# A change to a kernel

A Trainium2 kernel in Tile for eight cores. Each change is traced through the code before it is run; then its result is given, and at the end why.

## The inputs

From the reference program:

~~~python
D_MODEL = 1024
BATCH = 1
SEQ = 512
DEPTH = 1
N_META = 16
N_HEADS = 16
N_KV_HEADS = 4
HEAD_DIM = 64
Q_GROUP = N_HEADS // N_KV_HEADS
WINDOW = 128
BLOCK = 128
SSM_WIDTH = D_MODEL // 2
SSM_GROUP_CH = 16
SSM_GROUPS = SSM_WIDTH // SSM_GROUP_CH
SSM_STATE = 64
N_DIR = 2
DT_MIN = 1e-3
DT_MAX = 1e-1
D_FF = 2816
EPS = 1e-6
NEG = -1e30
ATTN_Q = N_HEADS * HEAD_DIM
ATTN_KV = N_KV_HEADS * HEAD_DIM
SPLITS = [ATTN_Q, ATTN_Q + ATTN_KV, ATTN_Q + 2 * ATTN_KV,
          ATTN_Q + 2 * ATTN_KV + SSM_WIDTH,
          ATTN_Q + 2 * ATTN_KV + SSM_WIDTH + D_MODEL]
IN_COLS = ATTN_Q + 2 * ATTN_KV + SSM_WIDTH + 2 * D_MODEL
kernel_name = "hybrid_s5_swa_macaron_encoder"
~~~

The reference program's inputs, by name, type and shape, before any split over the cores:

~~~text
x: bfloat16 [1, 512, 1024]
meta_tokens: bfloat16 [16, 1024]
ffn1_norm: bfloat16 [1, 1024]
ffn1_w_gate: bfloat16 [1, 1024, 2816]
ffn1_w_up: bfloat16 [1, 1024, 2816]
ffn1_w_down: bfloat16 [1, 2816, 1024]
mix_norm: bfloat16 [1, 1024]
w_in: bfloat16 [1, 1024, 4096]
ssm_lam_re: bfloat16 [1, 2, 32, 64]
ssm_lam_im: bfloat16 [1, 2, 32, 64]
ssm_log_dt: bfloat16 [1, 2, 32]
ssm_b_re: bfloat16 [1, 2, 32, 64, 16]
ssm_b_im: bfloat16 [1, 2, 32, 64, 16]
ssm_c_re: bfloat16 [1, 2, 32, 16, 64]
ssm_c_im: bfloat16 [1, 2, 32, 16, 64]
ssm_d: bfloat16 [1, 512]
ssm_w_glu: bfloat16 [1, 512, 512]
attn_sink: bfloat16 [1, 16]
w_branch_ssm: bfloat16 [1, 512, 1024]
w_branch_attn: bfloat16 [1, 1024, 1024]
w_out: bfloat16 [1, 1024, 1024]
ffn2_norm: bfloat16 [1, 1024]
ffn2_w_gate: bfloat16 [1, 1024, 2816]
ffn2_w_up: bfloat16 [1, 1024, 2816]
ffn2_w_down: bfloat16 [1, 2816, 1024]
final_norm: bfloat16 [1024]
~~~

## The kernel

This version passes the check below. Parts that the changes do not touch are left out, as marked.

~~~python
import numpy as np
from concourse import mybir
import concourse.bass as bass
AF = mybir.ActivationFunctionType
ALU = mybir.AluOpType
BF = mybir.dt.bfloat16
F32 = mybir.dt.float32
G = [list(range(8))]
ALLC = ("core_a", "core_b", "hbm")
FF = 352
FT = [(0, 128), (128, 128), (256, 96)]
EPS = 1e-6
def input_shard_spec():
    s = {}
    for n in ("ffn1", "ffn2"):
# ... lines 16 to 21 left out
    s["attn_sink"] = (None, ALLC)
    return s
def _tables():
    import ml_dtypes
    bf = ml_dtypes.bfloat16
    p = np.arange(128)
    cb = np.zeros((128, 260), np.float32)
    cb[:, 0:128] = np.eye(128)
    cb[:, 128:256] = 0.5 * np.eye(128)
    cb[:, 256] = ((p // 16) % 2 == 0)
    cb[:, 257] = ((p // 16) % 2 == 1)
# ... lines 33 to 41 stand in the diff
        cols = []
        for r in rs:
            rel = r * 64 + np.arange(64) - 128
            d = np.abs(q - rel[None, :]).astype(np.float32)
            cols.append(np.where(d <= 128, d, np.float32(1e30)))
        return np.concatenate(cols + [np.zeros((128, 17), np.float32)], 1)
    dist = np.concatenate([variant(range(0, 6)), variant(range(2, 6)), variant(range(0, 4))], 1)
    slopes = 2.0 ** (-8.0 * np.arange(1, 17) / 16)
    return cb.astype(bf), cf, dist.astype(bf), slopes.astype(np.float32)[None, :]
def kernel(tc, ins, outs):
    nc = tc.nc
    out = outs[0]
    V, S, P, T, SP = nc.vector, nc.scalar, nc.gpsimd, nc.tensor, nc.sync
    ctab, ftab, dtab, stab = _tables()
    with tc.sbuf_pool(name="sb", bufs=1) as pool, tc.psum_pool(name="ps", bufs=1) as pp:
        region = tc.manual_schedule(engines={mybir.EngineType.PE, mybir.EngineType.Activation, mybir.EngineType.Pool, mybir.EngineType.DVE})
        region.__enter__()
        cur = [pool]
        work = [None]
        def phase(nm):
# ... lines 62 to 64 left out
            if nm:
                work[0] = tc.sbuf_pool(name=nm, bufs=1, reuse_waits="tile")
                cur[0] = work[0].__enter__()
        phase("ph1")
        def sb(shape, dt, name, tag=None):
            return pool.tile(shape, dt, name=name, tag=tag or name)
        def sw(shape, dt, name, tag=None, bufs=1):
            return cur[0].tile(shape, dt, name=name, tag=tag or name, bufs=bufs)
        def psA(name, shape=(128, 512), dt=F32):
            return pp.tile(list(shape), dt, name=name, tag="A", bufs=4)
        def psB(name, shape=(128, 512), dt=F32):
            return pp.tile(list(shape), dt, name=name, tag="B", bufs=2)
        def psC(name, shape=(128, 512), dt=F32):
            return pp.tile(list(shape), dt, name=name, tag="C", bufs=2)
        pid = SP.partition_id()
        x = ins["x"][0]
        meta = ins["meta_tokens"]
        xt = {}
        xv = x.rearrange("(r h l) c -> h r l c", h=2, l=32)
        def load_x(hf):
            for rh in range(2):
                t = sw([128, 1024], BF, f"xt{hf}{rh}")
                xt[hf, rh] = t
                (S if (hf, rh) == (0, 1) else SP).dma_start(out=t[:], in_=xv[hf, 4 * rh:4 * rh + 4])
        const_b = nc.inline_tensor(ctab, name="ctab")
        const_f = nc.inline_tensor(ftab, name="ftab")
        const_d = nc.inline_tensor(dtab, name="dtab")
# ... lines 92 to 106 stand in the diff
            S.dma_start(out=rawL[4 * ri:4 * ri + 4], in_=ins[ln][0].rearrange("d g p -> g d p"))
        for d in range(2):
            S.dma_start(out=dtb[64 * d:64 * d + 64, :], in_=ins["ssm_log_dt"][0, d].partition_broadcast(64))
        g1 = sb([128, 8], BF, "g1")
        xm = sw([16, 1024], BF, "xm")
        mv = meta.rearrange("(r h) c -> h r c", h=2)
        P.dma_start(out=xm[:], in_=mv)
        P.dma_start(out=g1[:], in_=ins["ffn1_norm"][0].rearrange("(k p) -> p k", p=128))
        g1f = sb([128, 8], F32, "g1f")
        def cuts(n, k):
            e = [n * i // (2 * k) * 2 for i in range(k + 1)]
            return list(zip(e[:-1], e[1:]))
        w = {}
        def load_ffn(n, step):
# ... lines 121 to 126 left out
            for k in range(0, 8, step):
                SP.dma_start(out=wg[:, k:k + step, :], in_=gsrc[:, k:k + step, :])
            for k in range(0, 8, step):
                SP.dma_start(out=wu[:, k:k + step, :], in_=usrc[:, k:k + step, :])
        def load_down(n):
            wd = w[n][2]
            for i, (o, m) in enumerate(FT):
                for c, e in cuts(1024, 1 if n == "ffn1" else 3):
                    SP.dma_start(out=wd[0:m, i, c:e], in_=ins[n + "_w_down"][0, o:o + m, c:e])
# ... lines 136 to 140 left out
        cf = sb([128, 130], F32, "cf")
        sink = sb([128, 2], BF, "sink")
        def pool_loads():
            for ri, (cn, bn) in enumerate((("ssm_c_re", "ssm_b_re"), ("ssm_c_im", "ssm_b_im"))):
                P.dma_start(out=rawC[64 * ri:64 * ri + 64], in_=ins[cn][0].rearrange("d g c p -> (g c) d p"))
                for d in range(2):
                    P.dma_start(out=Bt[64 * d:64 * d + 64, ri], in_=ins[bn][0, d].rearrange("g p c -> p g c"))
            P.dma_start(out=dcol[:], in_=ins["ssm_d"][0].rearrange("(a q) -> q a", q=32))
            P.dma_start(out=g2[:], in_=ins["mix_norm"][0].rearrange("(k p) -> p k", p=128))
            P.dma_start(out=cf[:], in_=const_f[:, :])
            P.dma_start(out=sink[:], in_=ins["attn_sink"][0].partition_broadcast(128))
# ... lines 152 to 154 left out
        for hf in range(2):
            t = sw([33, 1024], BF, f"xo{hf}")
            SP.dma_start(out=t[0:32, :], in_=x[bass.ds(pid * 64 + 32 * hf, 32), :])
            SP.dma_start(out=t[32:33, :], in_=meta[bass.ds(pid * 2 + hf, 1), :])
            xo.append(t)
        slope = sb([128, 2], F32, "slope")
        SP.dma_start(out=slope[:], in_=const_s[0, bass.ds(pid * 2, 2)].partition_broadcast(128))
        win = ins["w_in"][0].rearrange("(k p) n -> p k n", p=128)
        wk = sb([128, 8, 128], BF, "wkv")
        SP.dma_start(out=wk[:, :, 0:64], in_=win[:, :, bass.ds((pid // 2) * 64 + 1024, 64)])
        SP.dma_start(out=wk[:, :, 64:128], in_=win[:, :, bass.ds((pid // 2) * 64 + 1280, 64)])
        wuu = sb([128, 8, 64], BF, "wuu")
        SP.dma_start(out=wuu[:], in_=win[:, :, bass.ds(pid * 64 + 1536, 64)])
        wq = sb([128, 8, 128], BF, "wq")
        SP.dma_start(out=wq[:], in_=win[:, :, bass.ds(pid * 128, 128)])
        wgt = sb([128, 8, 2048], BF, "wgt", tag="wgt")
        for k in range(8):
            for c, e in cuts(2048, 5):
                SP.dma_start(out=wgt[:, k, c:e], in_=win[:, k, 2048 + c:2048 + e])
        wglu = sb([128, 4, 512], BF, "wglu")
        src = ins["ssm_w_glu"][0].rearrange("(k p) n -> p k n", p=128)
        for k in range(4):
            SP.dma_start(out=wglu[:, k, :], in_=src[:, k, :])
        def load_sq(nm, kk):
            t = (sw if nm == "w_out" else sb)([128, kk, 1024], BF, nm)
# ... lines 180 to 184 left out
        wbs = load_sq("w_branch_ssm", 4)
        wba = load_sq("w_branch_attn", 8)
        cnt = [0]
        def copy(o, i):
            cnt[0] += 1
            if cnt[0] % 2:
                S.copy(o, i)
            else:
                V.tensor_copy(o, i)
        HX = sw([128, 2, 8, 8, 33], BF, "HX", tag="HX")
        def norm_sum(t, n, nm, use_act):
# ... lines 196 to 201 left out
            return t, n, nm, xn, ss
        def norm_rs(a):
            t, n, nm, xn, ss = a
            ms = sb([128, 1], F32, "ms" + nm)
            V.tensor_scalar(out=ms[0:n, :], in0=ss[0:n, :], scalar1=1.0 / 1024, scalar2=EPS, op0=ALU.mult, op1=ALU.add)
            rs = sb([128, 1], F32, "rs" + nm)
            P.tensor_tensor(out=rs[0:n, :], in0=ms[0:n, :], in1=mhalf[0:n, 0:1], op=ALU.pow)
            return t, n, xn, rs
        def norm_scale(a):
            t, n, xn, rs = a
            V.tensor_scalar(out=xn[0:n, :], in0=t[0:n, :], scalar1=rs[0:n, 0:1], scalar2=None, op0=ALU.mult)
            return xn
        xns = {}
        def x_tr(hf, rh):
            xn = xns[hf, rh]
            pt = psA(f"pt{hf}{rh}", (128, 8, 128), BF)
            for k in range(8):
                T.transpose(out=pt[:, k, :], in_=xn[:, 128 * k:128 * k + 128], identity=ident)
            na = 4 if hf == 0 else 8 if rh == 0 else 0
            if na:
                for k in range(na):
                    S.activation(out=HX[:, hf, k, 4 * rh:4 * rh + 4, 0:32], in_=pt[:, k, :].rearrange("p (r l) -> p r l", l=32), func=AF.Copy, scale=g1f[:, k:k + 1])
# ... lines 224 to 227 left out
        def meta_tr():
            xn = xns["m"]
            pt = psA("ptm", (128, 8, 16), BF)
            for k in range(8):
                T.transpose(out=pt[:, k, :], in_=xn[0:16, 128 * k:128 * k + 128], identity=ident[0:16, 0:16])
# ... lines 233 to 235 left out
        def gate_up(n, hf, rhs, N, hook=lambda i, ph: None):
            wg, wu, _ = w[n]
            acts = []
            for i, (o, m) in enumerate(FT):
                pg = psA(f"pg{n}{hf}{i}")
                for k in range(8):
                    T.matmul(pg[0:m, 0:N], lhsT=wg[:, k, o:o + m], rhs=rhs(k), start=(k == 0), stop=(k == 7))
                sg = pool.tile([128, 264], BF, name=f"sg{n}{hf}{i}", tag="sg", bufs=3)
                S.activation(out=sg[0:m, 0:N], in_=pg[0:m, 0:N], func=AF.Silu)
                hook(i, "g")
                pu = psA(f"pu{n}{hf}{i}")
                for k in range(8):
                    T.matmul(pu[0:m, 0:N], lhsT=wu[:, k, o:o + m], rhs=rhs(k), start=(k == 0), stop=(k == 7))
                a = pool.tile([128, 264], BF, name=f"act{n}{hf}{i}", tag="act", bufs=6)
                V.tensor_tensor(out=a[0:m, 0:N], in0=pu[0:m, 0:N], in1=sg[0:m, 0:N], op=ALU.mult)
                acts.append(a)
                hook(i, "u")
            return acts
        def ffn1_half(hf, hook):
            acts = gate_up("ffn1", hf, lambda k: HX[:, hf, k, :, :].rearrange("p r l -> p (r l)"), 264, hook)
            wd = w["ffn1"][2]
            part = sw([128, 8, 8, 33], BF, f"part{hf}", tag=f"part{hf}")
            for c in range(8):
                pd = psB(f"pd{hf}{c}")
                for i, (o, m) in enumerate(FT):
                    T.matmul(pd[:, 0:264], lhsT=wd[0:m, i, 128 * c:128 * c + 128], rhs=acts[i][0:m, 0:264], start=(i == 0), stop=(i == 2))
                (V.tensor_copy if c % 3 == 1 else S.copy)(part[:, :, c, :], pd[:, 0:264].rearrange("p (s l) -> p s l", l=33))
            recv = sw([128, 8, 264], BF, f"recv{hf}", tag=f"recv{hf}")
            with tc.collective(replica_groups=G, shared_outs=[recv[:]], sems=1) as cc:
                inc = cc.remote_dma_broadcast_einops(recv[:], part[:].rearrange("p s c l -> p s (c l)"), remote_sem=cc.sems[0], rearrange="R p S f -> S p R f")
                cc.wait_inc(cc.sems[0], inc, acquire=[recv[:]])
            return recv
        h1T = sb([128, 2, 8, 33], F32, "h1T")
        hnO = sb([128, 2, 8, 33], BF, "hnO")
        HN = []
        def rms_T(hps, L, gcol, dst, nm):
            sq = pool.tile([128, 8, 64], BF, name="sq" + nm, tag="sq", bufs=2)
            S.activation(out=sq[:, :, 0:L], in_=hps, func=AF.Square)
            hg = pool.tile([128, 8, 64], F32, name="hg" + nm, tag="hg", bufs=2)
# ... lines 275 to 286 stand in the diff
            psr = psC("psr" + nm)
            T.matmul(psr[:, 0:L], lhsT=onesf[0:L, :], rhs=dg[0:L, 0:L], start=True, stop=True)
            V.tensor_tensor(out=dst, in0=hg[:, :, 0:L], in1=psr[:, 0:L].unsqueeze(1).broadcast_to([128, 8, L]), op=ALU.mult)
        def mid_half(hf, recv):
            ph = psC(f"ph{hf}")
            for c in range(8):
                T.matmul(ph[:, 33 * c:33 * c + 33], lhsT=xo[hf][0:33, 128 * c:128 * c + 128], rhs=ident[0:33, 0:33], start=(c == 0), stop=False)
            for r in range(8):
                T.matmul(ph[:, 0:264], lhsT=halfi, rhs=recv[:, r, :], start=False, stop=(r == 7))
            hv = ph[:, 0:264].rearrange("p (c l) -> p c l", l=33)
            rms = rms_T(hv, 33, g2, hnO[:, hf, :, :], f"m{hf}")
            next(rms)
            S.copy(h1T[:, hf, :, :], hv)
            yield
            next(rms)
            yield
            next(rms, None)
            with tc.collective(replica_groups=G, shared_outs=[HN[hf][:]], sems=1) as cc:
                inc = cc.remote_dma_broadcast_einops(HN[hf][:].rearrange("p r c l -> p r (c l)"), hnO[:, hf, :, :].rearrange("p c l -> p (c l)"), remote_sem=cc.sems[0], repeat="R p f -> S p R f")
                cc.wait_inc(cc.sems[0], inc, acquire=[HN[hf][:]])
# ... lines 307 to 310 left out
        P.memset(KM[:, 16:17], 0.0)
        QT = sb([128, 8, 64], BF, "QT")
        Um = sb([128, 2, 2, 4, 33], BF, "Um")
        def proj_u(hf):
            pu = psA(f"pU{hf}")
            for gp in range(2):
                for k in range(8):
                    for s4 in range(4):
                        T.matmul(pu[32 * s4:32 * s4 + 32, 64 * gp:64 * gp + 64], lhsT=wuu[:, k, 32 * gp:32 * gp + 32],
                                 rhs=HN[hf][:, :, k, s4:32:4], start=(k == 0), stop=(k == 7), tile_position=(0, 32 * s4))
            for gp in range(2):
                for k in range(8):
                    for e in range(2):
                        s4 = 2 * e + hf
                        T.matmul(pu[32 * s4:32 * s4 + 32, 128 + 4 * gp:132 + 4 * gp], lhsT=wuu[:, k, 32 * gp:32 * gp + 32],
                                 rhs=HN[hf][:, e::2, k, 32], start=(k == 0), stop=(k == 7), tile_position=(0, 32 * s4))
            for m in range(2):
# ... lines 328 to 332 left out
                for gp in range(2):
                    o = Um[:, m, gp, :, 1:33].rearrange("p a (R h q) -> p R h q a", h=2, q=2)[:, :, hf]
                    i_ = pu[:, 64 * gp:64 * gp + 64].rearrange("p (R q a) -> p R q a", q=2, a=4)
                    if m == 0:
                        V.tensor_scalar(out=o, in0=i_, scalar1=maskf[:, m:m + 1], scalar2=None, op0=ALU.mult)
                    else:
                        S.activation(out=o, in_=i_, func=AF.Copy, scale=maskf[:, m:m + 1])
        def proj_kv(hf):
# ... lines 341 to 346 left out
            S.copy(KT[0:64, :, hs], kx[:, :, 0:32])
            S.copy(VT[64:128, :, hs], vx[:, :, 0:32])
            S.copy(KT[64:128, :, hs], kx[:, :, 0:32])
            S.copy(KM[0:64, 8 * hf:8 * hf + 8], kx[:, :, 32])
            S.copy(VMt[64:128, 8 * hf:8 * hf + 8], vx[:, :, 32])
            S.copy(KM[64:128, 8 * hf:8 * hf + 8], kx[:, :, 32])
        def proj_q(hf):
# ... lines 354 to 356 left out
            S.activation(out=QT[:, :, 32 * hf:32 * hf + 32], in_=pq[:, 0:256].rearrange("p (r l) -> p r l", l=32), func=AF.Copy, scale=-0.125)
# ... lines 358 to 368 left out
        def ssm_setup():
# ... lines 370 to 423 left out
            ch = act(neg, AF.Sin)
# ... lines 425 to 438 left out
            M = t4(2)
            V.tensor_copy(M[:, 1], LP[:, 1, 1, :])
            V.scalar_tensor_tensor(out=M[:, 0], in0=sh2, scalar=-2.0, in1=mc, op0=ALU.mult, op1=ALU.add)
            e1 = tt(csn[:], csn[:], ALU.mult, 2)
            yield 5 * D
# ... lines 444 to 447 left out
            def double(tab, m, x1, x2):
                V.tensor_tensor(out=x1[:, :, 0:m, :], in0=tab[:, :, 1:1 + m, :], in1=tab[:, 0, m:m + 1, :].unsqueeze(1).broadcast_to([128, 2, m, 4]), op=ALU.mult)
                V.tensor_tensor(out=x2[:, :, 0:m, :], in0=tab[:, :, 1:1 + m, :], in1=tab[:, 1, m:m + 1, :].unsqueeze(1).broadcast_to([128, 2, m, 4]), op=ALU.mult)
                yield
                V.tensor_tensor(out=tab[:, 0, m + 1:2 * m + 1, :], in0=x1[:, 0, 0:m, :], in1=x2[:, 1, 0:m, :], op=ALU.subtract)
                V.tensor_tensor(out=tab[:, 1, m + 1:2 * m + 1, :], in0=x1[:, 1, 0:m, :], in1=x2[:, 0, 0:m, :], op=ALU.add)
                yield
            def doubles(tab, ms, x1, x2):
                for m in ms:
                    yield from double(tab, m, x1, x2)
            lp = doubles(LP, (1, 2, 4, 8), c1t, c2t)
            f1 = tt(M[:], b2(lr), ALU.mult, 2)
            f2 = tt(M[:], b2(li), ALU.mult, 2)
            next(lp)
            FF_ = t4(2)
            V.tensor_tensor(out=FF_[:, 0], in0=f1[:, 0], in1=f2[:, 1], op=ALU.add)
            V.tensor_tensor(out=FF_[:, 1], in0=f1[:, 1], in1=f2[:, 0], op=ALU.subtract)
            next(lp)
            F = tt(FF_[:], b2(rden[:]), ALU.mult, 2)
            yield 9 * 0.1
            ph = csn
            sqp = e1
            for it in range(4):
                nx = t4(2)
                V.tensor_tensor(out=nx[:, 0], in0=sqp[:, 0], in1=sqp[:, 1], op=ALU.subtract)
                V.scalar_tensor_tensor(out=nx[:, 1], in0=ph[:, 0], scalar=2.0, in1=ph[:, 1], op0=ALU.mult, op1=ALU.mult)
                next(lp, None)
                if it < 3:
                    sqp = tt(nx[:], nx[:], ALU.mult, 2)
                next(lp, None)
                ph = nx
                yield 7 * 0.09
# ... lines 480 to 488 left out
            V.tensor_tensor(out=BB[:, 1], in0=u1[:, 1], in1=u2[:, 0], op=ALU.add)
            for _ in lp:
                pass
            yield 0.9
# ... lines 493 to 497 left out
            P.memset(LPo[:], 0.0)
            for ri in range(2):
                P.tensor_copy(LPo[0:64, ri, 0:17], LP[0:64, ri])
                P.tensor_copy(LPo[64:128, ri, 1:18], LP[64:128, ri, ::-1, :])
            for ri in range(2):
                P.tensor_copy(LBo[0:64, ri], LP[0:64, ri, 15::-1, :])
            P.tensor_copy(LBo[64:128], LP[64:128, :, 0:16, :])
            P.memset(Bz[:], 0.0)
            for g in range(4):
                o = 16 * (g % 2)
                for d in range(2):
                    pr = slice(64 * d, 64 * d + 64)
                    P.tensor_copy(Bz[pr, d, :, g, o:o + 16], BB[pr, :, g, :])
            P.memset(Dm[:], 0.0)
            P.tensor_copy(dcf[:], dcol[:])
            for gp in range(2):
                P.tensor_scalar(out=Dm[0:32, gp, 240:256], in0=cb[0:32, 260:276], scalar1=dcf[:, gp:gp + 1], scalar2=None, op0=ALU.mult)
            yy = sw([128, 2, 16, 2, 16], F32, "yy")
            LBB = sw([128, 2, 2, 4, 128], BF, "LBB")
            def lbb(E_, gp, ri, y1, y2):
                bb = lambda v: v[:, 2 * gp:2 * gp + 2, :].unsqueeze(1).broadcast_to([128, 16, 2, 16])
                lb = lambda v: v[:, :, 2 * gp:2 * gp + 2].unsqueeze(3).broadcast_to([128, 16, 2, 16])
                E_.tensor_tensor(out=y1, in0=bb(BB[:, ri]), in1=lb(LBo[:, 0]), op=ALU.mult)
                yield
                E_.tensor_tensor(out=y2, in0=bb(BB[:, 1 - ri]), in1=lb(LBo[:, 1]), op=ALU.mult)
                yield
                E_.tensor_tensor(out=LBB[:, ri, gp].rearrange("p a (s e c) -> p (a s) e c", e=2, c=16), in0=y1, in1=y2, op=ALU.subtract if ri == 0 else ALU.add)
                yield
            lbq.append(lbb(P, 1, 0, yy[:, 0], yy[:, 1]))
            lbq.append(lbb(P, 1, 1, yy[:, 0], yy[:, 1]))
            V.memset(Ej[:, 0, 0, :], 1.0)
            V.memset(Ej[:, 1, 0, :], 0.0)
            V.tensor_copy(Ej[:, 0, 1, :], ph[:, 0])
            V.tensor_scalar(out=Ej[:, 1, 1, :], in0=ph[:, 1], scalar1=cf[:, 128:129], scalar2=None, op0=ALU.mult)
# ... lines 532 to 535 left out
            yield 0.8
# ... lines 537 to 543 left out
            for ri in range(2):
                for h in range(2):
                    hs = slice(2 * h, 2 * h + 2)
                    V.tensor_tensor(out=v1[:], in0=bc(CT[:, ri, hs]), in1=bl(LPo[:, 0, :, hs]), op=ALU.mult)
                    next(ej, None)
                    yield 0.8
                    V.tensor_tensor(out=v2[:], in0=bc(CT[:, 1 - ri, hs]), in1=bl(LPo[:, 1, :, hs]), op=ALU.mult)
                    next(ej, None)
                    yield 0.8
                    V.scalar_tensor_tensor(out=CL[:, ri, hs].rearrange("p g k -> p (g k)"), in0=v1[:].rearrange("p g k c -> p (g k c)"), scalar=1.0 if ri == 0 else -1.0,
                                           in1=v2[:].rearrange("p g k c -> p (g k c)"), op0=ALU.mult, op1=ALU.subtract)
                    next(ej, None)
                    yield 0.8
            for _ in ej:
                pass
            V.tensor_copy(Pj[0:64, :, 1:33, :], Ej[0:64, :, 0:32, :])
            V.tensor_copy(Pj[64:128, :, 0:32, :], Ej[64:128, :, 1:33, :])
            yield 0.4
            for ri in range(2):
                for _ in lbb(V, 0, ri, v1[:, 0:2, 0:16, :].rearrange("p e s c -> p s e c"), v2[:, 0:2, 0:16, :].rearrange("p e s c -> p s e c")):
                    yield 0.6
            setup_done[0] = True
            for gp in range(2):
                pT = psB(f"pT{gp}")
                for s4 in range(4):
                    o = (3 - s4) * 16
                    po_ = pT[32 * s4:32 * s4 + 32, :]
                    T.matmul(po_[:, 0:448], lhsT=ident[:, 0:32], rhs=Dm[:, gp, o:o + 448], start=True, stop=False, tile_position=(0, 32 * s4))
                    for idx in range(4):
                        e, ri = idx // 2, idx % 2
                        g = 2 * gp + e
                        T.matmul(po_[:, 0:256 - o], lhsT=Bz[:, 1, ri, g, :], rhs=CL[:, ri, g, 32 + o:288], start=False, stop=False, tile_position=(0, 32 * s4))
                        T.matmul(po_[:, 240 - o:448], lhsT=Bz[:, 0, ri, g, :], rhs=CL[:, ri, g, 0:208 + o], start=False, stop=(idx == 3), tile_position=(0, 32 * s4))
                S.copy(TT[:, gp, :], pT[:, 0:448])
            yield 0.0
            for ri in range(2):
                pl = psC(f"pl{ri}", (128, 8, 128), BF)
                for i in range(8):
                    T.transpose(out=pl[:, i, :], in_=LBB[:, ri, i // 4, i % 4, :], identity=ident)
                S.copy(BL[:, ri].rearrange("p a b c -> p (a b) c"), pl[:])
# ... lines 584 to 586 left out
        def bias_setup():
# ... lines 588 to 590 left out
            P.tensor_scalar(out=sf[:], in0=sink[:], scalar1=-1.0, scalar2=None, op0=ALU.mult)
            for h in range(2):
                V.tensor_scalar(out=bias[:, h, :], in0=dist[:], scalar1=slope[:, h:h + 1], scalar2=None, op0=ALU.mult)
                for o, n, _ in VAR:
                    V.tensor_copy(bias[:, h, o + n - 1:o + n], sf[:, h:h + 1])
        def v_setup():
            pv = psA("pv", (128, 5, 64), BF)
            for b in range(4):
                T.transpose(out=pv[:, b, :], in_=VT[64:128, 2 * b:2 * b + 2, :].rearrange("p r l -> p (r l)"), identity=ident[64:128, 64:128])
            T.transpose(out=pv[0:16, 4, :], in_=VMt[64:128, :], identity=ident[64:128, 64:128])
# ... lines 601 to 607 left out
        def att_s(i):
            b, h, o, n, nr, r0 = blk(i)
            pr = slice(64 * h, 64 * h + 64)
            ps = psA(f"sc{i}")
            q = QT[pr, 2 * b:2 * b + 2, :].rearrange("p r l -> p (r l)")
            T.matmul(ps[:, 0:64 * nr], lhsT=q, rhs=KT[pr, r0:r0 + nr, :].rearrange("p r l -> p (r l)"), start=True, stop=True)
            T.matmul(ps[:, 64 * nr:n], lhsT=q, rhs=KM[pr, :], start=True, stop=True)
            at["s", i] = ps
        def att_m(i):
            b, h, o, n, nr, r0 = blk(i)
            s = cur[0].tile([128, 401], F32, name=f"s{i}", tag="s", bufs=3)
            mn = cur[0].tile([128, 1], F32, name=f"mn{i}", tag="mn", bufs=3)
            V.tensor_tensor_reduce(out=s[:, 0:n], in0=at["s", i][:, 0:n], in1=bias[:, h, o:o + n], scale=1.0, scalar=3.0e38, op0=ALU.add, op1=ALU.min, accum_out=mn[:])
            p = cur[0].tile([128, 401], BF, name=f"p{i}", tag="p", bufs=3)
            sm = cur[0].tile([128, 1], F32, name=f"sm{i}", tag="sm", bufs=3)
            S.activation(out=p[:, 0:n], in_=s[:, 0:n], func=AF.Exp, scale=-1.0, bias=mn[:], accum_out=sm[:])
            at["p", i] = p, sm
        def att_n(i):
            b, h, o, n, nr, r0 = blk(i)
            p, sm = at["p", i]
            rc = cur[0].tile([128, 1], F32, name=f"rc{i}", tag="rc", bufs=3)
            V.reciprocal(out=rc[:], in_=sm[:])
            pn = cur[0].tile([128, 400], BF, name=f"pn{i}", tag="pn", bufs=3)
            V.tensor_scalar(out=pn[:, 0:n - 1], in0=p[:, 0:n - 1], scalar1=rc[:, 0:1], scalar2=None, op0=ALU.mult)
            at["n", i] = pn
        def att_t(i):
            b, h, o, n, nr, r0 = blk(i)
            nb = nr // 2
            pn = at["n", i]
            pt = psB(f"ptp{i}", (128, 4, 128), BF)
# ... lines 638 to 644 stand in the diff
        def att_v(b):
            _, _, o, n, nr, r0 = blk(2 * b)
            nb = nr // 2
            Pt = [at["t", 2 * b], at["t", 2 * b + 1]]
            py = psC(f"py{b}")
            b0 = r0 // 2
            for j in range(nb):
                for h in range(2):
                    T.matmul(py[64 * h:64 * h + 64, 0:128], lhsT=Vk[:, b0 + j, :], rhs=Pt[h][:, j, :], start=(j == 0), stop=False, tile_position=(0, 64 * h))
            for h in range(2):
                T.matmul(py[64 * h:64 * h + 64, 0:128], lhsT=Vm[:, :], rhs=Pt[h][0:16, 3, :], start=False, stop=True, tile_position=(0, 64 * h))
            (S.copy if b % 2 else V.tensor_copy)(yT[:, 128 * b:128 * b + 128], py[:, 0:128])
        def ssm_main(res):
            pb = psC("pb")
# ... lines 659 to 663 left out
            yield
# ... lines 665 to 672 left out
            V.tensor_tensor(out=w_[:, 0], in0=t1[:, 0], in1=t2[:, 1], op=ALU.add)
# ... lines 674 to 676 left out
            V.tensor_tensor_scan(out=W[0:64, 1:264], data0=rf[0:64, 0:263], data1=wf[0:64, 0:263], initial=0.0, op0=ALU.mult, op1=ALU.add)
            V.tensor_tensor_scan(out=W[64:128, 262::-1], data0=rf[64:128, 263:0:-1], data1=wf[64:128, 263:0:-1], initial=0.0, op0=ALU.mult, op1=ALU.add)
# ... lines 679 to 683 left out
            V.tensor_tensor(out=X[:, 1], in0=t1[:, 1], in1=t2[:, 0], op=ALU.add)
            yield
            for gp in range(2):
                py = psB(f"pyS{gp}")
# ... lines 688 to 695 left out
            zz = sw([64, 512], BF, "zz")
            with tc.collective(replica_groups=G, shared_outs=[zz[:]], sems=1) as cc:
                inc = cc.remote_dma_broadcast_einops(zz[:], z[:].rearrange("p t g c -> p t (g c)"), remote_sem=cc.sems[0], rearrange="R (S q) t c -> S (q t) (R c)")
                cc.wait_inc(cc.sems[0], inc, acquire=[zz[:]])
            res.append(zz)
        tgs = sb([128, 8, 64], BF, "tgs")
        tga = sb([128, 8, 64], BF, "tga")
        def gates():
            for dst, off, nm in ((tgs, 0, "s"), (tga, 1024, "a")):
                pg = psB("pgt" + nm)
                for c in range(8):
                    for k in range(8):
                        T.matmul(pg[:, 64 * c:64 * c + 64], lhsT=wgt[:, k, off + 128 * c:off + 128 * c + 128], rhs=hnO[:, :, k, 0:32], start=(k == 0), stop=(k == 7))
                S.activation(out=dst[:].rearrange("p c l -> p (c l)"), in_=pg[:], func=AF.Tanh, scale=0.5)
        setup = ssm_setup()
        def pump(budget):
            while budget > 0 and not setup_done[0]:
                budget -= next(setup)
        def pool_step(k):
            while k and lbq:
                if next(lbq[0], 1) == 1:
                    lbq.pop(0)
                else:
                    k -= 1
        onesf = sb([64, 128], F32, "onesf")
# ... lines 721 to 726 left out
        P.tensor_copy(g1f[:], g1[:])
# ... lines 728 to 734 left out
        next(setup)
        pool_loads()
        P.memset(onesf[:], 1.0)
        P.tensor_copy(identf[:], ident[0:64, 0:64])
        tmp = {}
        def hook0(i, ph):
            if (i, ph) == (0, "u"):
                pump(0.4)
                tmp[0] = norm_sum(xt[1, 0], 128, "10", True)
                tmp[1] = norm_sum(xt[1, 1], 128, "11", True)
                pump(1.0)
                tmp[0] = norm_rs(tmp[0])
            if (i, ph) == (1, "g"):
                tmp[1] = norm_rs(tmp[1])
                xns[1, 0] = norm_scale(tmp[0])
                xns[1, 1] = norm_scale(tmp[1])
            if (i, ph) == (1, "u"):
                x_tr(1, 0)
                pump(1.0)
            if (i, ph) == (2, "u"):
                x_tr(1, 1)
        r0 = ffn1_half(0, hook0)
        pump(2.0)
        HN += [sb([128, 8, 8, 33], BF, f"HN{hf}") for hf in range(2)]
        m0 = mid_half(0, r0)
# ... lines 760 to 776 stand in the diff
        next(m1)
        pump(0.6)
# ... lines 779 to 788 stand in the diff
        Vm = sw([16, 64], BF, "Vm")
        yT = sw([128, 512], BF, "yT")
        X = sw([128, 2, 4, 33], BF, "X")
        z = sw([32, 16, 4, 16], BF, "z")
        g3 = sb([128, 8], BF, "g3")
        P.dma_start(out=g3[:], in_=ins["ffn2_norm"][0].rearrange("(k p) -> p k", p=128))
        gf = sb([128, 256], BF, "gf")
        for qd in range(4):
            P.dma_start(out=gf[32 * qd:32 * qd + 32, :], in_=ins["final_norm"][256 * qd:256 * qd + 256].partition_broadcast(32))
        bias_setup()
# ... lines 799 to 851 stand in the diff
            p2 = psB(f"p2{hc}")
            cs_ = slice(256 * hc, 256 * hc + 256)
            for c in range(4):
                for k in range(8):
                    T.matmul(p2[:, 64 * c:64 * c + 64], lhsT=wba[:, k, 512 * hc + 128 * c:512 * hc + 128 * c + 128], rhs=yr[:, k, :], start=(k == 0), stop=(k == 7))
            V.scalar_tensor_tensor(out=mB[:, cs_], in0=tga[:].rearrange("p c l -> p (c l)")[:, cs_], scalar=1.0, in1=p2[:, 0:256], op0=ALU.add, op1=ALU.mult)
            V.scalar_tensor_tensor(out=mg[:].rearrange("p c l -> p (c l)")[:, cs_], in0=mA[:, cs_], scalar=0.5, in1=mB[:, cs_], op0=ALU.mult, op1=ALU.add)
        po = psC("po")
        for c in range(8):
            for k in range(8):
                T.matmul(po[:, 64 * c:64 * c + 64], lhsT=wout[:, k, 128 * c:128 * c + 128], rhs=mg[:, k, :], start=(k == 0), stop=(k == 7))
        h2T = sb([128, 8, 64], F32, "h2T")
        for hf in range(2):
            V.scalar_tensor_tensor(out=h2T[:, :, 32 * hf:32 * hf + 32], in0=po[:].rearrange("p (c l) -> p c l", l=64)[:, :, 32 * hf:32 * hf + 32], scalar=0.5, in1=h1T[:, hf, :, 0:32], op0=ALU.mult, op1=ALU.add)
        hn2 = sb([128, 2, 8, 32], BF, "hn2")
        HN2 = []
        for hf in range(2):
            for _ in rms_T(h2T[:, :, 32 * hf:32 * hf + 32], 32, g3, hn2[:, hf, :, :], f"f{hf}"):
                pass
            t = sb([128, 8, 264], BF, f"HN2{hf}", tag=f"HN{hf}")[:, :, 0:256]
            HN2.append(t)
            with tc.collective(replica_groups=G, shared_outs=[t], sems=1) as cc:
                inc = cc.remote_dma_broadcast_einops(t, hn2[:, hf].rearrange("p c l -> p (c l)"), remote_sem=cc.sems[0], repeat="R p f -> S p R f")
                cc.wait_inc(cc.sems[0], inc, acquire=[t])
        h2h = sb([128, 8, 64], BF, "h2h")
# ... lines 877 to 930 stand in the diff
~~~

## The check

Each version is built for the chip and then run in the instruction-level simulator with its race detector on. The run must end, and the outputs must be finite and agree with the reference within bounds. A version can fail by a data race, a semaphore race, a deadlock, NaN or inf, wrong values, a read of memory that it has not written, or a refusal by the build. The simulator fills memory that was never written with NaN and refuses most reads of bytes that still belong to an earlier tile. Tile gives a tile its slot at its first write; tiles of one tag take their slots in the order in which the code first writes them, while other ready work may be reordered; a deadlock over slots is found when the kernel is built.

## Change 1, to the kernel above

~~~diff
--- before.py
+++ after.py
@@ -33,9 +33,12 @@
     m16 = np.zeros((128, 16), np.float32)
     for i in range(32):
         m16[i, i % 16] = 1.0
-    cb = np.concatenate([cb, m16], 1)
+    sel = np.zeros((128, 2, 32), np.float32)
+    for t in range(2):
+        sel[p, t, 16 * t + p % 16] = 0.5
+    cb = np.concatenate([cb, m16, sel.reshape(128, 64)], 1)
     cf = np.zeros((128, 130), np.float32)
-    cf[:, 0:128] = (p[:, None] % 32) == (p[None, :] % 32)
+    cf[:, 0:128] = ((p[:, None] % 32) == (p[None, :] % 32)) / 1024
     cf[:, 128] = np.where(p < 64, 1.0, -1.0)
     q = np.arange(128)[:, None]
     def variant(rs):
@@ -92,15 +95,20 @@
         const_s = nc.inline_tensor(stab, name="stab")
         ones = sb([128, 128], BF, "ones")
         P.memset(ones[:], 1.0)
+        epst = sb([1, 1], F32, "epst")
+        P.memset(epst[:], EPS)
+        mean1 = sb([128, 1], BF, "mean1")
+        P.memset(mean1[:], 1.0 / 1024)
         mhalf = sb([128, 1], F32, "mhalf")
         P.memset(mhalf[:], -0.5)
         load_x(0)
-        cb = sb([128, 276], BF, "cb")
+        cb = sb([128, 340], BF, "cb")
         SP.dma_start(out=cb[:], in_=const_b[:, :])
         warm = sb([128, 1], F32, "warm")
         S.activation(out=warm[:], in_=ones[:, 0:1], func=AF.Exp)
         ident = cb[:, 0:128]
         halfi = cb[:, 128:256]
+        sel = cb[:, 276:340].rearrange("p (t m) -> p t m", t=2)
         rawL = sw([8, 2, 64], BF, "rawL")
         dtb = sw([128, 4], BF, "dtb")
         for ri, ln in enumerate(("ssm_lam_re", "ssm_lam_im")):
@@ -275,12 +283,11 @@
             V.tensor_tensor(out=hg[:, :, 0:L], in0=hps, in1=gcol[:].unsqueeze(2).broadcast_to([128, 8, L]), op=ALU.mult)
             yield
             pss = psC("pss" + nm)
+            T.matmul(pss[0:L, 0:1], lhsT=onesf[0:1, 0:L], rhs=epst[:], start=True, stop=False)
             for c in range(8):
-                T.matmul(pss[0:L, 0:1], lhsT=sq[:, c, 0:L], rhs=ones[:, 0:1], start=(c == 0), stop=(c == 7))
-            ms = pool.tile([64, 1], F32, name="msT" + nm, tag="msT", bufs=2)
-            S.activation(out=ms[0:L, :], in_=pss[0:L, 0:1], func=AF.Copy, scale=1.0 / 1024, bias=EPS)
+                T.matmul(pss[0:L, 0:1], lhsT=sq[:, c, 0:L], rhs=mean1[:], start=False, stop=(c == 7))
             rs = pool.tile([64, 1], F32, name="rsT" + nm, tag="rsT", bufs=2)
-            P.tensor_tensor(out=rs[0:L, :], in0=ms[0:L, :], in1=mhalf[0:L, :], op=ALU.pow)
+            P.tensor_tensor(out=rs[0:L, :], in0=pss[0:L, 0:1], in1=mhalf[0:L, :], op=ALU.pow)
             dg = pool.tile([64, 64], F32, name="dgT" + nm, tag="dgT", bufs=2)
             P.tensor_scalar(out=dg[0:L, 0:L], in0=identf[0:L, 0:L], scalar1=rs[0:L, 0:1], scalar2=None, op0=ALU.mult)
             yield
@@ -638,7 +645,7 @@
             for j in range(nb):
                 T.transpose(out=pt[:, j, :], in_=pn[:, 128 * j:128 * j + 128], identity=ident)
             T.transpose(out=pt[0:16, 3, :], in_=pn[:, 64 * nr:64 * nr + 16], identity=ident)
-            pT = cur[0].tile([128, 4, 128], BF, name=f"pT{i}", tag="pTs", bufs=4)
+            pT = cur[0].tile([128, 4, 128], BF, name=f"pT{i}", tag="pTs", bufs=5)
             (S.copy if i % 2 else V.tensor_copy)(pT[:, 0:nb, :], pt[:, 0:nb, :])
             S.copy(pT[0:16, 3, :], pt[0:16, 3, :])
             at["t", i] = pT
@@ -760,17 +767,20 @@
         def hook1(i, ph):
             if (i, ph) == (0, "u"):
                 pool_step(3)
-                pump(1.4)
+                pump(2.0)
             if (i, ph) == (1, "u"):
-                pump(1.2)
+                pump(1.8)
                 next(m0)
             if (i, ph) == (2, "g"):
+                pump(0.6)
                 next(m0)
             if (i, ph) == (2, "u"):
+                pump(0.6)
                 next(m0, None)
+                pool_step(1)
         r1 = ffn1_half(1, hook1)
-        pool_step(1)
-        pump(2.0)
+        pool_step(2)
+        pump(2.6)
         m1 = mid_half(1, r1)
         proj_kv(0)
         proj_q(0)
@@ -779,10 +789,9 @@
         next(m1)
         proj_u(0)
         next(m1, None)
+        gates()
+        pump(99.0)
         pool_step(9)
-        pump(99.0)
-        for _ in setup:
-            pass
         phase("ph2")
         bias = sw([128, 2, 947], F32, "bias")
         Vk = sw([128, 4, 64], BF, "Vk")
@@ -799,53 +808,64 @@
         wout = load_sq("w_out", 8)
         load_ffn("ffn2", 1)
         load_down("ffn2")
-        gates()
+        glu_res = []
+        def glu():
+            pz = psC("pz", (128, 4, 64), BF)
+            for k in range(4):
+                T.transpose(out=pz[:, k, :], in_=zz[:, 128 * k:128 * k + 128], identity=ident[0:64, 0:64])
+            zT = sw([128, 4, 64], BF, "zT")
+            V.tensor_copy(zT[:], pz[:])
+            pgl = psC("pgl")
+            for c in range(4):
+                for k in range(4):
+                    T.matmul(pgl[:, 64 * c:64 * c + 64], lhsT=wglu[:, k, 128 * c:128 * c + 128], rhs=zT[:, k, :], start=(k == 0), stop=(k == 3))
+            tgl = sw([128, 256], BF, "tgl")
+            S.activation(out=tgl[:], in_=pgl[:, 0:256], func=AF.Tanh, scale=0.5)
+            ys = sw([128, 4, 64], BF, "ys")
+            V.scalar_tensor_tensor(out=ys[:].rearrange("p c l -> p (c l)"), in0=tgl[:], scalar=1.0, in1=zT[:].rearrange("p c l -> p (c l)"), op0=ALU.add, op1=ALU.mult)
+            p1 = psB("p1")
+            for c in range(8):
+                for k in range(4):
+                    T.matmul(p1[:, 64 * c:64 * c + 64], lhsT=wbs[:, k, 128 * c:128 * c + 128], rhs=ys[:, k, :], start=(k == 0), stop=(k == 3))
+            mA = sw([128, 512], F32, "mA")
+            V.scalar_tensor_tensor(out=mA[:], in0=tgs[:].rearrange("p c l -> p (c l)"), scalar=1.0, in1=p1[:], op0=ALU.add, op1=ALU.mult)
+            glu_res.append(mA)
         zres = []
         sm_ = ssm_main(zres)
         proj_u(1)
-        next(sm_)
         proj_kv(1)
         proj_q(1)
         v_setup()
         att_s(0)
         att_s(1)
+        for _ in setup:
+            pass
+        next(sm_)
         next(sm_)
         next(sm_, None)
         zz = zres[0]
+        att_s(2)
         att_m(0)
+        att_m(1)
+        att_n(0)
         for i in range(8):
+            if i + 3 < 8:
+                att_s(i + 3)
             if i + 2 < 8:
-                att_s(i + 2)
+                att_m(i + 2)
             if i + 1 < 8:
-                att_m(i + 1)
-            att_n(i)
+                att_n(i + 1)
             att_t(i)
             if i % 2 == 0 and i:
                 att_v(i // 2 - 1)
+            if i == 6:
+                glu()
         att_v(3)
         yr = sw([128, 8, 64], BF, "yr")
         with tc.collective(replica_groups=G, shared_outs=[yr[:]], sems=1) as cc:
             inc = cc.remote_dma_broadcast_einops(yr[:], yT[:].rearrange("p (s l) -> p s l", l=64), remote_sem=cc.sems[0], rearrange="R p S f -> S p R f")
             cc.wait_inc(cc.sems[0], inc, acquire=[yr[:]])
-        pz = psC("pz", (128, 4, 64), BF)
-        for k in range(4):
-            T.transpose(out=pz[:, k, :], in_=zz[:, 128 * k:128 * k + 128], identity=ident[0:64, 0:64])
-        zT = sw([128, 4, 64], BF, "zT")
-        V.tensor_copy(zT[:], pz[:])
-        pgl = psC("pgl")
-        for c in range(4):
-            for k in range(4):
-                T.matmul(pgl[:, 64 * c:64 * c + 64], lhsT=wglu[:, k, 128 * c:128 * c + 128], rhs=zT[:, k, :], start=(k == 0), stop=(k == 3))
-        tgl = sw([128, 256], BF, "tgl")
-        S.activation(out=tgl[:], in_=pgl[:, 0:256], func=AF.Tanh, scale=0.5)
-        ys = sw([128, 4, 64], BF, "ys")
-        V.scalar_tensor_tensor(out=ys[:].rearrange("p c l -> p (c l)"), in0=tgl[:], scalar=1.0, in1=zT[:].rearrange("p c l -> p (c l)"), op0=ALU.add, op1=ALU.mult)
-        p1 = psB("p1")
-        for c in range(8):
-            for k in range(4):
-                T.matmul(p1[:, 64 * c:64 * c + 64], lhsT=wbs[:, k, 128 * c:128 * c + 128], rhs=ys[:, k, :], start=(k == 0), stop=(k == 3))
-        mA = sw([128, 512], F32, "mA")
-        V.scalar_tensor_tensor(out=mA[:], in0=tgs[:].rearrange("p c l -> p (c l)"), scalar=1.0, in1=p1[:], op0=ALU.add, op1=ALU.mult)
+        mA = glu_res[0]
         mB = sw([128, 512], F32, "mB")
         mg = sw([128, 8, 64], BF, "mg")
         for hc in range(2):
@@ -877,54 +897,79 @@
         V.tensor_copy(h2h[:], h2T[:])
         h2l = sb([128, 8, 64], BF, "h2l")
         V.tensor_tensor(out=h2l[:], in0=h2T[:], in1=h2h[:], op=ALU.subtract)
-        def ffn2_half(hf, hook=lambda i, ph: None):
-            acts = gate_up("ffn2", hf, lambda k: HN2[hf].rearrange("p r (k t i) -> p k t r i", k=8, t=2)[:, k], 256, hook)
+        def ffn2_chunk(ch, hook=lambda i, ph: None):
+            hf, t0, nt = ch
+            nm = f"{hf}{t0}"
+            N = 128 * nt
+            rhs = lambda k: HN2[hf].rearrange("p r (k t i) -> p k t r i", k=8, t=2)[:, k, t0:t0 + nt]
+            acts = gate_up("ffn2", nm, rhs, N, hook)
             wd = w["ffn2"][2]
-            pdn = sw([128, 2, 1024], BF, f"pdn{hf}", tag=f"part{hf}")
-            for t in range(2):
+            pdn = sw([128, 2, 1024], BF, f"pdn{nm}", tag="pdn", bufs=2)[:, 0:nt, :]
+            for t in range(nt):
                 for c in range(2):
-                    pd = psB(f"pe{hf}{t}{c}")
+                    pd = psB(f"pe{nm}{t}{c}")
                     for i, (o, m) in enumerate(FT):
                         T.matmul(pd[:], lhsT=acts[i][0:m, 128 * t:128 * t + 128], rhs=wd[0:m, i, 512 * c:512 * c + 512], start=(i == 0), stop=(i == 2))
-                    copy(pdn[:, t, 512 * c:512 * c + 512], pd[:])
-            rd = rdt[:, hf]
+                    (V.tensor_copy if c else S.copy)(pdn[:, t, 512 * c:512 * c + 512], pd[:])
+            rd = sw([128, 2, 1024], BF, f"rd{nm}", tag=f"rd{nm}")[:, 0:nt, :]
             with tc.collective(replica_groups=G, shared_outs=[rd], sems=1) as cc:
-                inc = cc.remote_dma_broadcast_einops(rd, pdn[:], remote_sem=cc.sems[0], rearrange="R (S i) t c -> S (t i) R c")
+                inc = cc.remote_dma_broadcast_einops(rd, pdn, remote_sem=cc.sems[0], rearrange="R (S i) t c -> S (R i) t c")
                 cc.wait_inc(cc.sems[0], inc, acquire=[rd])
             return rd
-        def final_half(hf, rd):
-            ph = psC(f"phf{hf}")
-            first = [True] * 4
+        def final_chunk(ch, rd):
+            hf, t0, nt = ch
+            nm = f"{hf}{t0}"
+            ph = psC(f"phf{nm}")
             for c in range(2):
                 for part_ in (h2h, h2l):
                     for qd in range(4):
                         T.matmul(ph[32 * qd:32 * qd + 32, 128 * c:128 * c + 128], lhsT=part_[:, 2 * qd + c, 32 * hf:32 * hf + 32], rhs=ident,
                                  start=(c == 0 and part_ is h2h), stop=False, tile_position=(0, 32 * qd))
-            for r in range(8):
+            yield
+            for t in range(nt):
                 for qd in range(4):
-                    T.matmul(ph[32 * qd:32 * qd + 32, 0:256], lhsT=halfi[0:32, 0:32], rhs=rd[:, r, 256 * qd:256 * qd + 256], start=False, stop=(r == 7), tile_position=(0, 32 * qd))
-            sqf = pool.tile([128, 256], BF, name=f"sqf{hf}", tag="sqf")
-            ssf = sb([128, 1], F32, f"ssf{hf}")
+                    T.matmul(ph[32 * qd:32 * qd + 32, 0:256], lhsT=sel[:, t0 + t, :], rhs=rd[:, t, 256 * qd:256 * qd + 256], start=False, stop=(t == nt - 1), tile_position=(0, 32 * qd))
+            sqf = pool.tile([128, 256], BF, name=f"sqf{nm}", tag="sqf")
+            ssf = sb([128, 1], F32, f"ssf{nm}")
             S.activation(out=sqf[:], in_=ph[:, 0:256], func=AF.Square, accum_out=ssf[:])
-            p1_ = psC(f"pssf{hf}")
-            T.matmul(p1_[:, 0:1], lhsT=cf[:, 0:128], rhs=ssf[:], start=True, stop=True)
-            ms = sb([128, 1], F32, f"msf{hf}")
-            V.tensor_scalar(out=ms[:], in0=p1_[:, 0:1], scalar1=1.0 / 1024, scalar2=EPS, op0=ALU.mult, op1=ALU.add)
-            rs = sb([128, 1], F32, f"rsf{hf}")
-            P.tensor_tensor(out=rs[:], in0=ms[:], in1=mhalf[:, 0:1], op=ALU.pow)
-            of = sb([128, 256], BF, f"of{hf}")
+            yield
+            p1_ = psC(f"pssf{nm}")
+            T.matmul(p1_[:, 0:1], lhsT=onesf[0:1, 0:128], rhs=epst[:], start=True, stop=False)
+            T.matmul(p1_[:, 0:1], lhsT=cf[:, 0:128], rhs=ssf[:], start=False, stop=True)
+            rs = sb([128, 1], F32, f"rsf{nm}")
+            P.tensor_tensor(out=rs[:], in0=p1_[:, 0:1], in1=mhalf[:], op=ALU.pow)
+            of = sb([128, 256], BF, f"of{nm}")
             V.scalar_tensor_tensor(out=of[:], in0=ph[:, 0:256], scalar=rs[:, 0:1], in1=gf[:], op0=ALU.mult, op1=ALU.mult)
-            fin = sw([128, 8, 256], BF, f"fin{hf}", tag=f"recv{hf}")
+            fin = sw([128, 8, 256], BF, f"fin{nm}", tag=f"fin{nm}")
             with tc.collective(replica_groups=G, shared_outs=[fin[:]], sems=1) as cc:
                 inc = cc.remote_dma_broadcast_einops(fin[:], of[:], remote_sem=cc.sems[0], repeat="R p f -> S p R f")
                 cc.wait_inc(cc.sems[0], inc, acquire=[fin[:]])
             ov = out[0].rearrange("(r h l) (q c) -> q h l r c", h=2, l=32, q=4)
+            l0, l1 = 16 * t0, 16 * (t0 + nt)
             for qd in range(4):
-                (SP if qd % 2 == 0 else S).dma_start(out=ov[qd, hf], in_=fin[32 * qd:32 * qd + 32, :, :])
+                (SP if qd % 2 == 0 else S).dma_start(out=ov[qd, hf, l0:l1], in_=fin[32 * qd + l0:32 * qd + l1, :, :])
         phase("ph3")
-        rdt = sb([32, 2, 8, 1024], BF, "rdt", tag="wgt")
-        q0 = ffn2_half(0)
-        q1 = ffn2_half(1, lambda i, ph: final_half(0, q0) if (i, ph) == (1, 'u') else None)
-        final_half(1, q1)
+        CH = [(0, 0, 2), (1, 0, 1), (1, 1, 1)]
+        rd0 = ffn2_chunk(CH[0])
+        f0 = final_chunk(CH[0], rd0)
+        def hookB(i, ph):
+            if (i, ph) == (1, "u"):
+                next(f0)
+            if (i, ph) == (2, "g"):
+                next(f0)
+            if (i, ph) == (2, "u"):
+                next(f0, None)
+        rd1 = ffn2_chunk(CH[1], hookB)
+        f1 = final_chunk(CH[1], rd1)
+        next(f1)
+        def hookC(i, ph):
+            if (i, ph) == (1, "u"):
+                next(f1)
+            if (i, ph) == (2, "g"):
+                next(f1, None)
+        rd2 = ffn2_chunk(CH[2], hookC)
+        f2 = final_chunk(CH[2], rd2)
+        for _ in f2:
+            pass
         phase(None)
         region.__exit__(None, None, None)
~~~

### Trace

1. The diff in order.
   - Tables: `cb` gains `sel`, 276 to 340 columns; `cf[:, 0:128]` is divided by 1024.
   - New constants: `epst` [1,1] F32 and `mean1` [128,1] BF, both memset; `sel` is a view of `cb`.
   - `rms_T`: EPS enters by a K=1 matmul, the `msT` tile goes, and Pool takes the power from `pss`.
   - `pTs`: bufs 4 to 5.
   - `hook1` and after: pump budgets and `pool_step` counts.
   - `gates()` moves ahead of `phase("ph2")`; the draining `for _ in setup` moves behind it.
   - Attention loop: one more score tile in flight (tag A); the GLU block becomes `glu()`, called at i == 6.
   - FFN2: halves become chunks (0,0,2), (1,0,1), (1,1,1); new `pdn`, `rd`, `fin` tags, a new einops pattern, `sel` in the reduction, `final_chunk` a generator with Pool power from `p1_`.

2. Tables. `cb` starts [128,260], `m16` makes 276, `sel.reshape(128, 64)` makes 340, matching `sb([128, 340]...)`. The view `cb[:, 276:340]` splits into t=2, m=32. `Dm` still reads columns 260:276. These columns agree.

3. New constants. `epst` is written by `P.memset(epst[:], EPS)` and `mean1` by `P.memset(mean1[:], 1.0 / 1024)` at the start. `onesf` is created after `rms_T` is defined, but `P.memset(onesf[:], 1.0)` is written before `ffn1_half(0, hook0)`, and the first body of `rms_T` runs only when `hook1` reaches `next(m0)`. The names and bytes exist in time.

4. Sum in `pss`. The first matmul has lhsT `onesf[0:1, 0:L]` and rhs `epst[:]`: K=1, M=L (33 for m0 and m1), N=1, `start=True`. For m0 and m1 it clears the bank's bits over two quadrants and writes EPS. The eight following matmuls use `start=False`, lhsT `sq[:, c, 0:L]`, rhs 1/1024, and add onto column 0; the last has c == 7. The value is mean square plus EPS, as the removed Activation produced. 1/1024 is exact in bfloat16. The arithmetic holds.

5. Is the next reader legal? The removed pair was `S.activation(out=ms[0:L, :], in_=pss[0:L, 0:1], ...)`, which brought the sum into SBUF, then a Pool power from `ms`. The new line is `P.tensor_tensor(out=rs[0:L, :], in0=pss[0:L, 0:1], in1=mhalf[0:L, :], op=ALU.pow)`. `P` is bound by `V, S, P, T, SP = nc.vector, nc.scalar, nc.gpsimd, nc.tensor, nc.sync`, so this is GpSimd. `pss` is `psC("pss" + nm)`, from `pp = tc.psum_pool(...)`, so it lies in PSUM. No SBUF copy of it is left.
   The Trainium skill's page on PSUM states that GpSimd has no PSUM read port and that any GpSimd instruction with a PSUM operand fails the back end's BIR verifier. The engine is named explicitly, not `nc.any`, so nothing in the printed code redirects it. The line is reached for m0, m1 and both f halves.

6. Second occurrence: `P.tensor_tensor(out=rs[:], in0=p1_[:, 0:1], in1=mhalf[:], op=ALU.pow)`, with `p1_ = psC(f"pssf{nm}")`. The removed line there was a Vector read of `p1_` into `ms`. The same refusal applies, three more times. Finding: an operand the hardware does not allow.

7. Generators. `mid_half` yields three times in all counting the segments driven by `next(m0)`, `next(m0)`, `next(m0, None)`: first segment, `dg`, then the broadcast. `HN` is filled before `hook1` runs. Budgets only move setup work earlier. This closes.

8. `gates()` reads `hnO[:, :, k, 0:32]`, both halves. The second half is written in `m1`, ended by `next(m1, None)` just above. `wgt` is loaded long before. Closed.

9. Setup across the phase change. `pump(99.0)` stops once `setup_done[0] = True`; the last step taken by it ends at `yield 0.0`, after `S.copy(TT...)`. The `pl` transposes, reading `LBB[:, ri, i // 4, i % 4, :]`, then run from `for _ in setup`, after `phase("ph2")`. `LBB` comes from `sw(...)`, called while `cur[0]` was ph1's pool. The body of `phase` is partly left out, so whether that pool is already released cannot be read off. If it is, tiles of ph2 such as `bias` may take those bytes before the transposes read them. A possible second fault, a read of another tile's data; it is not certain. The Pool part of `LBB` itself is written: `pool_step(9)` comes before the phase change.

10. Attention. Tag A has 4 slots. Scores 0, 1, 2 precede the loop; `att_m(0)` and `att_m(1)` consume 0 and 1; trip 0 issues score 3 and consumes 2; trip 4 issues score 7 and consumes 6. At most three or four are live. `pTs` with 5: at i=2, tiles 0 to 2 exist before `att_v(0)` reads 0 and 1; at i=6, tiles 4 to 6. Enough.
    `glu()` runs at i=6, after `zz = zres[0]`; its `pz` and `pgl` rotate through C after `py2`'s copy can free a slot, and `p1` takes a B slot that `ptp` releases. `mA` is returned by `glu_res[0]`. No cycle shows.

11. FFN2 chunks. In chunk 0, N=256, rhs columns run (t r i), so `pdn` partition is 16r+i for each t. The pattern `R (S i) t c -> S (R i) t c` leaves partition 16R+i on the receiver, 128 in all. `sel[p, t, 16 * t + p % 16] = 0.5` sums the eight R into output row 16t+i, scaled by one half. For chunk (1,1,1), `sel[:, 1, :]` fills rows 16 to 31, and the store takes `l0=16, l1=32`. Rows 0 to 15 carry only the residual, finite and not stored. The values agree.

12. Final generator: two yields. f0 gets three calls in `hookB`; f1 gets one outside and two in `hookC`; f2 is drained. At most `ph` and `p1_` of one chunk are live in C. `pdn` has two slots for three chunks, the first being sent before the third is written. `cf` is divided by 1024 and EPS is added by matmul, so the mean is right.

13. Weighing. Steps 5 and 6 hold on every schedule, because the operand is fixed in the instruction. Step 9 is possible only, and would show during building of the phase's memory or in the run. The forecast is a refusal by the build, over GpSimd reading `pss` in `rms_T`.

Verdict before the run: the build refuses it (chance of passing: 4 in 100).

### Result

The version was refused by the build.

~~~text
ValueError: I-775 (InstTensorTensor): ins[0], tensor 'pssm0_764', is in PSUM, which the Pool engine (nc.gpsimd) cannot read or write, and the compiler refuses it. Issue this instruction on nc.vector or nc.scalar, or give it a tensor in SBUF
~~~

## Trying a fix

Steps 5 and 6 found it. `pssm0_764` is the first `pss`, for `nm` = m0, and ins[0] is the `in0` of the Pool power. The repair must bring `pss` and its twin `p1_` into SBUF through ScalarE or VectorE; EPS and 1/1024 stay in the matmuls.

~~~diff
--- before.py
+++ after.py
@@ -288,5 +288,7 @@
                 T.matmul(pss[0:L, 0:1], lhsT=sq[:, c, 0:L], rhs=mean1[:], start=False, stop=(c == 7))
             rs = pool.tile([64, 1], F32, name="rsT" + nm, tag="rsT", bufs=2)
-            P.tensor_tensor(out=rs[0:L, :], in0=pss[0:L, 0:1], in1=mhalf[0:L, :], op=ALU.pow)
+            ms = pool.tile([64, 1], F32, name="msT" + nm, tag="msT", bufs=2)
+            S.copy(ms[0:L, :], pss[0:L, 0:1])
+            P.tensor_tensor(out=rs[0:L, :], in0=ms[0:L, :], in1=mhalf[0:L, :], op=ALU.pow)
             dg = pool.tile([64, 64], F32, name="dgT" + nm, tag="dgT", bufs=2)
             P.tensor_scalar(out=dg[0:L, 0:L], in0=identf[0:L, 0:L], scalar1=rs[0:L, 0:1], scalar2=None, op0=ALU.mult)
@@ -938,5 +940,7 @@
             T.matmul(p1_[:, 0:1], lhsT=cf[:, 0:128], rhs=ssf[:], start=False, stop=True)
             rs = sb([128, 1], F32, f"rsf{nm}")
-            P.tensor_tensor(out=rs[:], in0=p1_[:, 0:1], in1=mhalf[:], op=ALU.pow)
+            ms = sb([128, 1], F32, f"msf{nm}")
+            V.tensor_copy(ms[:], p1_[:, 0:1])
+            P.tensor_tensor(out=rs[:], in0=ms[:], in1=mhalf[:], op=ALU.pow)
             of = sb([128, 256], BF, f"of{nm}")
             V.scalar_tensor_tensor(out=of[:], in0=ph[:, 0:256], scalar=rs[:, 0:1], in1=gf[:], op0=ALU.mult, op1=ALU.mult)
~~~

Both Pool powers then read only SBUF, and the copies stand where the earlier version read the same sums, so the engine order brings no new cycle. The tiles add a few bytes per partition. The open risk is step 9: `LBB` comes from the pool of ph1, but its transposes are issued after `phase("ph2")`. That fault was hidden by the refusal and may show now; the new FFN2 pattern is a smaller risk. Chance of passing: 57 in 100.

The patched version deadlocked.

~~~text
concourse.bass_interp.DeadlockException: Deadlock detected!
Core 0, ins I-1255, BassTilePoolBoundary (release boundary of pool ph1) from kernel.py::66 deadlocked waiting for instruction I-1483, InstMatmult from kernel.py::591 to complete in instruction I-1255
Core 0, ins I-1255, BassTilePoolBoundary (release boundary of pool ph1) from kernel.py::66 deadlocked waiting for instruction I-1485, InstMatmult from kernel.py::591 to complete in instruction I-1255
Core 0, ins I-1255, BassTilePoolBoundary (release boundary of pool ph1) from 
~~~

### A second try, on top of the first

The first fault is gone: the build accepts both powers, and the fault that it hid, left open in step 9, now shows. The message, which is cut, says that I-1255, the release boundary of pool ph1, waits for matmuls I-1483 and I-1485 at line 591. These are likely transposes of `LBB`, a `sw` tile of ph1. `pump(99.0)` stops once `setup_done[0]` is true, at `yield 0.0`, before the `pl` loop. Change 1 moved `for _ in setup` behind `phase("ph2")`, so the boundary stands earlier in the trace than those readers, while their release must follow them: work behind the boundary that takes the bytes of `LBB` waits for those readers, and they likely wait in turn for that work. The repair tried here is to issue every reader of ph1 before `phase("ph2")`. Draining after `pool_step(9)` does so, with all parts of `LBB` written, and leaves `gates()` early.

~~~diff
--- before.py
+++ after.py
@@ -795,4 +795,6 @@
         pump(99.0)
         pool_step(9)
+        for _ in setup:
+            pass
         phase("ph2")
         bias = sw([128, 2, 947], F32, "bias")
@@ -841,6 +843,4 @@
         att_s(0)
         att_s(1)
-        for _ in setup:
-            pass
         next(sm_)
         next(sm_)
~~~

With the drain in front, no printed instruction issued after `phase("ph2")` reads `LBB`, so the boundary waits only for earlier work. `pool_step(9)` has room for all six Pool steps of the two queued generators, so both are spent before the transposes. The two `pl` tiles take C slots after the last `psr` is read. What remains is a fault in the FFN2 chunks that the deadlock hid: the partition pattern of `rd`, or its semaphores. Chance of passing: 80 in 100.

The patched version passed the check.

The run confirms both parts together: the copies out of PSUM and the drain before `phase("ph2")`; it was not made on a chip. The patch cures both faults for the check. Counted through the diffs, line 591 of the deadlocked version is the `T.transpose` that reads `LBB`. What held those transposes behind the boundary is inferred, because the message is cut. It gives up the overlap of the `pl` transposes with the start of ph2. Taking `LBB` from `sb` instead might keep that overlap for 4096 more bytes per partition; lines 584 to 586 are left out.

## Why change 1 failed

The deciding rule is in the message, and the Trainium skill's PSUM page states it too: GpSimd has no access to PSUM. Before the change `S.activation(out=ms[0:L, :], ...)` in `rms_T` and `V.tensor_scalar(out=ms[:], ...)` in the final norm protected these lines: each carried the sum into SBUF while scaling it and adding EPS. Once the matmuls did that arithmetic, the steps looked spare, but they were also the only way out of PSUM.

The second fault has its own rule. The release boundary of a pool waits for every access to its tiles, so no read or write of a ph1 tile may be issued behind a boundary on which its own progress depends. The old order emptied `setup` before `phase("ph2")`, which kept the transposes of `LBB` in front.

On a chip. The build refuses this version, so no program exists and nothing reaches a chip.

The trace in hindsight. The forecast was right, by the real cause. Step 5 decided it; step 6 found the second site, which the refusal did not reach.

Step 7 is false in one phrase: "`mid_half` yields three times in all". It has two yields, and a third `next` ends it; the three segments the step lists are right.

Step 9 looked at the right place and has the order right, but "A possible second fault, a read of another tile's data" misses its form. After the first try the fault showed as a deadlock: the boundary of ph1 held until its readers were done, so no bytes were taken early. The patched version drains `setup` in front of the boundary and passes, which also bears out the rest of the change as far as the check goes.

To carry over. When a change drops an intermediate copy or activation, check where the consumer's new operand lives: a matmul result in PSUM can go straight to Vector or Scalar, but not to a `nc.gpsimd` instruction. When it moves the rest of a generator behind a phase change, check which pool the tiles it still reads or writes come from.
